# A change to a kernel

A Trainium2 kernel in raw Bass. Each change is traced through the code before it is run; then its result is given, and at the end why.

## The inputs

From the reference program:

~~~python
D_MODEL = 1024
BATCH = 1
SEQ = 512
DEPTH = 2
N_EVEN = (DEPTH + 1) // 2
N_ODD = DEPTH // 2
M_WIDTH = D_MODEL // 2
M_HEADS = 4
M_HEAD_DIM = M_WIDTH // M_HEADS
M_CONV = 4
QKV_BLOCK = 4
M_CHUNK = 64
S_WIDTH = D_MODEL // 2
S_GROUP = 16
S_GROUPS = S_WIDTH // S_GROUP
S_STATE = 64
DT_MIN = 1e-3
DT_MAX = 1e-1
IN_EVEN = 2 * M_WIDTH + S_WIDTH
MIX_EVEN = M_WIDTH + S_WIDTH
H_EXPAND = 128
H_HEADS = D_MODEL // H_EXPAND
H_WIDTH = H_HEADS * H_EXPAND
H_CHUNK = 64
IN_ODD = 4 * H_WIDTH
D_FF = -(-8 * D_MODEL // (3 * 256)) * 256
EPS = 1e-6
GRID_W = 64
CHUNK = 128
Q_BLOCK = 128
N_HEADS = 8
N_KV_HEADS = 2
HEAD_DIM = 64
GQA_GROUP = N_HEADS // N_KV_HEADS
ATTN_WIDTH = N_HEADS * HEAD_DIM
KV_WIDTH = N_KV_HEADS * HEAD_DIM
SG_HEADS = 8
SG_HEAD_DIM = 64
SG_WIDTH = SG_HEADS * SG_HEAD_DIM
MIX_WIDTH = ATTN_WIDTH + SG_WIDTH
IN_WIDTH = ATTN_WIDTH + 2 * KV_WIDTH + 2 * SG_WIDTH
D_FF_2 = 2816
CONV_W = 3
ROPE_THETA = 10000.0
_drawn_inputs = setup_inputs
def setup_inputs(seed=0):
    out = dict(first_inputs(seed))
    for name, value in second_inputs(seed + 1).items():
        if name != "x":
            out[name + "_2"] = value
    return out
def setup_inputs(seed=0):
    import zlib
    import numpy as np
    out = dict(_drawn_inputs(seed))
    spreads = {}
    factors = {'ab_conv_b': 3.871,
     'ab_a_re': 8.0,
     'ab_b_glu': 8.0,
     'c_lb_raw': 7.497,
     'q_norm_g_2': 7.096,
     'k_norm_g_2': 7.112,
     'sg_norm_g_2': 6.507,
     'sg_b_2': 3.343,
     'conv_b_2': 5.971}
    for name, (base, spread) in spreads.items():
        noise = np.random.default_rng([zlib.crc32(name.encode()), seed]).standard_normal(out[name].shape)
        drawn = base * np.exp(spread * noise) if base else spread * noise
        out[name] = __import__('jax').numpy.asarray(drawn.astype(out[name].dtype))
    for name, factor in factors.items():
        out[name] = (out[name] * factor).astype(out[name].dtype)
    return out
~~~

## The kernel

This version passes the check below. Parts that the changes do not touch are left out, as marked.

~~~python
from contextlib import ExitStack, contextmanager
import numpy as np
import concourse.bass as bass
from concourse import mybir
F32 = mybir.dt.float32
F32R = mybir.dt.float32r
ALU = mybir.AluOpType
ACT = mybir.ActivationFunctionType
AX = mybir.AxisListType
P = 128
SEQ = 512
D = 1024
KD = D // P
TT = SEQ // P
D_FF = 2816
KF = D_FF // P
# ... lines 17 to 23 stand in the diff
BY_VECTOR = tuple(u for u in range(UNITS) if u % 5 in (1, 3))
AB_ORDER = (0, 1, 2, 3, 8, 9, 10, 11, 4, 5, 6, 7)
PARTNERS = (4, 0, 1, 2, 3)
# ... lines 27 to 43 left out
GROUPS, GW, STATE = 32, 16, 64
# ... lines 45 to 48 left out
HEAD = 64
# ... lines 50 to 57 left out
def plan_rows():
    at = 0
    for name, count in (("norm", 64), ("attn_norm", 16), ("ffn_norm", 16), ("conv_w", 16), ("conv_b", 4),
                        ("mh_gain", 4), ("skip", 4), ("s5_d", 4),
                        ("b_glu", 4), ("lb_raw", 16), ("c_gain", 8), ("attn_gain", 8), ("sg_gain", 8),
# ... lines 63 to 97 left out
class Count:
    def __init__(self):
        self.seen, self.shift = {}, {}
    def __call__(self, sem, by=1):
        self.seen[sem.name] = self.seen.get(sem.name, 0) + by
        return self.now(sem)
    def now(self, sem):
        value = self.seen.get(sem.name, 0)
        return value if sem.name not in self.shift else self.shift[sem.name] + value
    @contextmanager
    def loop(self, eng, times, per):
        before = dict(self.seen)
# ... lines 110 to 118 left out
def program(nc, a):
    ctx = ExitStack()
    with ctx:
# ... lines 122 to 129 left out
        def sem(name):
            return ctx.enter_context(nc.semaphore(name))
# ... lines 132 to 144 left out
        shifted, ident, ones = lead[:, 0:2 * P], lead[:, P:2 * P], lead[:, 2 * P:3 * P]
# ... lines 146 to 159 left out
        small = place("small", [P, 256])
# ... lines 161 to 164 left out
        def m(name, shape, kb, dt=F32):
            assert M0 + 1024 * kb + 4 * int(np.prod(shape[1:])) <= M1, name
            return place(name, shape, dt, at=M0 + int(1024 * kb))
# ... lines 168 to 201 left out
        s5_v = place("s5_v", [P, 16, GROUPS])
# ... lines 203 to 226 left out
        value_mean = small[:, 48:48 + TT]
        den_col, var_col, dev_col, scale_col, square_col = (
            small[:, 64 + 16 * v:80 + 16 * v].rearrange("p (h t) -> p h t", h=M_HEADS) for v in range(5))
        gate_sum = small[:, 152:152 + 96].rearrange("p (m g) -> p m g", m=12)
# ... lines 231 to 257 left out
        mixed = m("mixed", [P, SEQ], 44)
# ... lines 259 to 263 left out
        prob = tmp
        prob_t = [m("prob_t0", [P, TT, SEQ], 64), m("prob_t1", [P, TT, SEQ], 26),
                  hm("prob_t2", [P, TT, SEQ], 0), hm("prob_t3", [P, TT, SEQ], 16)]
        qk_sq = m("qk_sq", [P, 5, SEQ], 72)
        oa_parts = m("oa_parts", [P, 4, 2, SEQ], 72, F32R)
# ... lines 269 to 279 stand in the diff
        head_dev = small[:, 64:64 + 40]
        head_scale = small[:, 152:152 + 40]
        gate_dev = small[:, 104:104 + 32]
# ... lines 283 to 289 stand in the diff
        us_dram = nc.dram_tensor("us_dram", [4 * P, STEP, CH], F32, kind="Internal").ap()
        ys_dram = nc.dram_tensor("ys_dram", [4 * P, STEP, CH], F32, kind="Internal").ap()
        bank_free = [sem(f"bank{b}_free") for b in range(8)]
# ... lines 293 to 306 left out
        inv_ready, scale_ready, pool_step, pool_part = (sem(k) for k in ("inv_ready", "scale_ready", "pool_step", "pool_part"))
# ... lines 308 to 319 left out
        qk_squared, qk_in, qk_summed, qk_rooted, qk_inverted, qk_spread, k_turned, q_turned = (
            sem(f"qk_{k}") for k in ("squared", "in", "summed", "rooted", "inverted", "spread", "k", "q"))
# ... lines 322 to 324 left out
            sem(k) for k in ("vv_in", "sgw_turned", "sgw_copied", "vv_turned", "vv_copied", "vv_summed", "vv_rooted",
                             "vv_normal", "gate_mixed", "gated_ready"))
# ... lines 327 to 335 stand in the diff
            sem(f"lstm_{k}") for k in ("soft_ready", "tops_ready", "stab_ready", "low_row", "column_out", "top_out",
                                       "diag_ready", "weight_ready", "scored", "weighed"))
# ... lines 338 to 342 left out
        out_turned, out_ready, out_copied, out_stored = (sem(f"out_{k}") for k in ("turned", "ready", "copied", "stored"))
# ... lines 344 to 347 left out
        parts = [["ab_in", "ab_glu", "ab_out"], ["ffn1", "ffn2"], ["c_in", "c_out"], ["ffn1", "ffn2"],
# ... lines 349 to 352 left out
        N_SLABS = sum(SIZE[s] for part in parts for s in part)
        def col(name, i=0):
            c = ROWS[name] + i
            return par[:, c:c + 1]
# ... lines 357 to 366 left out
        def load_twice(queue, landed, src, first):
            r, b = first % P, first // P
            for h in range(2):
                queue.dma_start(rows[r:r + src.shape[0], b, HEAD * h:HEAD * h + HEAD], src).then_inc(landed, 16)
# ... lines 371 to 373 left out
        def _(sp):
# ... lines 375 to 399 left out
            def pairs(w, v, at):
# ... lines 401 to 455 left out
            def ffn(i):
                pairs(a["ffn_w1"][i], a["ffn_w3"][i], 0)
# ... lines 458 to 463 left out
            def conv_ffn(i):
                pairs(a["w_up_2"][i], a["w_up_2"][i], D_FF)
# ... lines 466 to 476 left out
        def _(pool):
            n = Count()
            load_rows(pool, gains_in, a["norm_g"].rearrange("l j (k p) -> (l j k) p", p=P), ROWS["norm"])
            def add_squares(sq, ring=KD):
                n(sq_ready, 1)
                for k in range(1, KD - 1):
                    pool.wait_ge(sq_ready, n(sq_ready))
                    if k > 1:
                        pool.wait_ge(pool_step, n(pool_step))
# ... lines 486 to 507 stand in the diff
                pool.wait_ge(top_ready, n(top_ready))
                nc.gpsimd.tensor_scalar(shift[:, c:c + 1], top_score[:, c:c + 1], -1.0, head_scale[:, k:k + 1],
                                        ALU.mult, ALU.mult).then_inc(max_ready, 1)
            pool.wait_ge(raw_full[RING - 1], 16)
            for key, name in (("attn_norm_g_2", "attn_norm"), ("ffn_norm_g_2", "ffn_norm"), ("ab_conv_b", "conv_b"),
                              ("ab_mh_gain", "mh_gain"), ("ab_skip", "skip"), ("ab_d", "s5_d"), ("ab_b_glu", "b_glu"),
                              ("c_lb_raw", "lb_raw"), ("c_g_gain", "c_gain"), ("attn_out_g_2", "attn_gain"),
# ... lines 515 to 544 left out
            for i in range(2):
# ... lines 546 to 550 left out
                for h in range(8):
                    pool.dma_start(sgb[HEAD * (h % 2):HEAD * (h % 2) + HEAD, h // 2],
                                   a["sg_b_2"][i, h].partition_broadcast(HEAD)).then_inc(late_in, 16)
                pool.wait_ge(qk_in, i + 1)
                for place_, j in enumerate(PARTNERS):
                    moved = qk_moved[place_ % 2]
                    if place_ >= 2:
                        pool.wait_ge(moved, n.now(moved))
                    if place_ == 4:
                        pool.wait_ge(q_roped, 4 * i + 1)
                    for r in range(8):
                        to, at_ = (P // 8) * r, (P // 8) * (r ^ 1)
# ... lines 563 to 579 stand in the diff
            n = Count()
            at = {"slab": 0, "bank": 0}
            def take(b):
                pe.wait_ge(bank_free[b], n(bank_free[b]))
                return bank[b]
            def product(hi, lo, slabs, tiles, last=None, halfway=None, turn_at=KD // 2, each=None):
                for _ in range(tiles):
                    out = take(at["bank"] % RING)
                    kt = 0
                    for many in slabs:
                        s = at["slab"] % RING
                        pe.wait_ge(lo_done, n(lo_done))
                        for k in range(many):
                            if last and kt == sum(slabs) - 1:
                                pe.wait_ge(*last)
# ... lines 595 to 608 left out
            def products(hi, lo, slabs, tiles, last=None):
                times = tiles // RING
                per = [(lo_done, RING * len(slabs))] + [(bank_free[b], 1) for b in range(RING)]
                if times == 1:
                    product(hi, lo, slabs, RING, last)
                    return
                with n.loop(pe, times, per):
                    product(hi, lo, slabs, RING, last)
                at["slab"] += (times - 1) * RING * len(slabs)
                at["bank"] += (times - 1) * RING
            def spin(out, times):
                for _ in range(times):
                    nc.tensor.matmul(out[:, 0:P], ident, ident, start=True, stop=True)
# ... lines 622 to 684 left out
            for t in range(TT + 1):
# ... lines 686 to 691 left out
                if t == 1:
                    pe.wait_ge(gains_in, 16 * row_dmas[gains_in])
                    nc.tensor.transpose(take(7)[:, 0:GAINS], rows[0:GAINS, 0], ident[0:GAINS, 0:GAINS]).then_inc(gains_turned, 1)
# ... lines 695 to 717 left out
            def turn_rows():
# ... lines 719 to 721 left out
                for b in range(ROW_BLOCKS):
                    r, c = block_rows(b), P * (b % 4)
                    nc.tensor.transpose(outs[b // 4][:, c:c + r], rows[0:r, b], ident[0:r, 0:r]).then_inc(par_turned, 1)
            def project():
# ... lines 726 to 729 left out
                nc.tensor.transpose(take(3)[:, 0:2 * GROUPS], s5_rows[:], ident[0:2 * GROUPS, 0:2 * GROUPS]).then_inc(s5_rows_turned, 1)
# ... lines 731 to 852 left out
            def tops(h):
                out = take(TOP_BANKS[h])
                nc.tensor.matmul(out[:], ident[0:M_HEADS, h:h + 1].to_broadcast([M_HEADS, P]), rowv[:, 3], start=True, stop=True).then_inc(top_out, 1)
# ... lines 856 to 1011 left out
            def gated(i):
# ... lines 1013 to 1058 left out
                def mix(j):
# ... lines 1060 to 1063 left out
                    for t in range(TT):
                        for hh in range(2):
                            mm = nc.tensor.matmul(out[HEAD * hh:HEAD * hh + HEAD, t * P:(t + 1) * P],
                                                  vv_tok[:, t, (2 * j + hh) * HEAD:(2 * j + hh + 1) * HEAD],
                                                  sgw_t[:, 2 * j + hh], start=True, stop=True)
# ... lines 1069 to 1076 left out
                def values(j, t):
                    b = VALUE_BANKS[i][j % 2]
# ... lines 1079 to 1082 left out
                    q = slice(t * P, (t + 1) * P)
                    for s in range(TT):
                        for h in (2 * j, 2 * j + 1):
                            r = HEAD * (h % 2)
                            mm = nc.tensor.matmul(out[r:r + HEAD, q], v_tok[:, s, HEAD * (h // 4):HEAD * (h // 4) + HEAD],
                                                  prob_t[h % 4][:, s, q], start=(s == 0), stop=(s == TT - 1))
                    if t == TT - 1:
                        mm.then_inc(head_done, 1)
                def turn_values():
                    out = take(5)
                    pe.wait_ge(v_in, n(v_in))
# ... lines 1094 to 1117 stand in the diff
                    if u == 1:
                        turn_values()
                    j, piece = (u - TT - 1) // (2 * TT), (u - TT - 1) % (2 * TT)
                    if j == 3:
                        values(3, piece)
                    elif j >= 0 and piece % 2:
# ... lines 1124 to 1132 stand in the diff
                first = at["bank"]
                def half(out, s, k0, k, hi, lo):
                    for w, v in ((w_hi, hi), (w_lo, hi), (w_hi, lo)):
# ... lines 1136 to 1141 left out
                for k in range(4):
                    pe.wait_ge(ua_split, n(ua_split))
# ... lines 1144 to 1148 left out
                pe.wait_ge(ua_summed, n(ua_summed))
                pe.wait_ge(oa_summed, n(oa_summed))
                for v, term in enumerate((ua_sum, oa_sum)):
# ... lines 1152 to 1155 left out
                for k in range(4):
                    pe.wait_ge(oa_split, n(oa_split))
                    for out, s in zip(outs, slots):
                        mm = half(out, s, 0, k, oa_hi, oa_lo)
                        if k == 3:
                            mm.then_inc(slab_done, 1)
                    if k == 1:
                        spreads = take(7), take((first + GROUP) % RING)
                        pe.wait_ge(inv_ready, n(inv_ready))
                        for v, out in enumerate(spreads):
                            for t in range(TT):
                                mm = nc.tensor.transpose(out[:, t * P:(t + 1) * P],
                                                         part_inv[:, TT * v + t:TT * v + t + 1].to_broadcast([P, P]), ident)
# ... lines 1169 to 1188 left out
            pe.wait_ge(x_ready, KD * (1 + len(parts)))
# ... lines 1190 to 1196 left out
        def _(act):
            n = Count()
            at = {"split": 0, "bank": 0}
            def split():
                if at["split"] < N_SLABS:
                    s = at["split"] % RING
                    act.wait_ge(raw_full[s], n(raw_full[s], 16))
                    nc.scalar.activation(w_hi[:, s], w_raw[:, s], ACT.Copy).then_inc(hi_done, 1)
# ... lines 1205 to 1223 left out
            def keep(k):
                act.wait_ge(x_raw_turned, k + 1)
                nc.scalar.activation(x[:, k], bank[k][:], ACT.Copy).then_inc(x_ready, 1)
                act.drain().then_inc(bank_free[k], 1)
            def high_of_normal(k):
                act.wait_ge(x_hat_turned, k + 1)
                nc.scalar.activation(h_hi[:, k], bank[4 + k % 4][:], ACT.Copy, scale=col("norm", k)).then_inc(h_high, 1)
# ... lines 1231 to 1237 left out
            def leave(y, sq, slabs, gain):
                first = at["bank"]
                load_root()
                for k in range(KD):
# ... lines 1242 to 1245 left out
                    nc.scalar.activation(sq[:, k], bank[b][:], ACT.Square).then_inc(sq_ready, 1)
                    if k < KD - 1:
                        split()
                    nc.scalar.activation(y[:, k], bank[b][:], ACT.Copy, scale=col("norm", gain + k)).then_inc(bank_free[b], 1)
# ... lines 1250 to 1256 left out
            def project():
                v = [s5_v[:, i] for i in range(16)]
                def main_in(t):
                    slab()
                    b = turned_bank()
                    nc.scalar.activation(xm[:, t], bank[b][:], ACT.Copy).then_inc(bank_free[b], 1)
# ... lines 1263 to 1302 left out
                for i in range(GROUPS // 4):
                    act.wait_ge(prep["pe_to_scalar"], n(prep["pe_to_scalar"]))
                    nc.scalar.activation(s5_in[:, 4 * i:4 * i + 4], bank[4 + i % 4][:].rearrange("p (g w) -> p g w", g=4),
                                         ACT.Copy).then_inc(bank_free[4 + i % 4], 1)
# ... lines 1307 to 1313 left out
                for j in range(STEP):
                    act.wait_ge(prep["pe_to_scalar"], n(prep["pe_to_scalar"]))
                    nc.scalar.activation(s5_conv[:, :, j], bank[5 + j % 3][:].rearrange("p (g w) -> p g w", g=GROUPS),
                                         ACT.Copy).then_inc(bank_free[5 + j % 3], 1)
# ... lines 1318 to 1327 left out
            def s5_core():
                for i in range(4):
                    act.wait_ge(s5["pe_to_scalar"], n(s5["pe_to_scalar"]))
                    nc.scalar.activation(s5_state[:, i], bank[4 + i][:].rearrange("p (g c) -> p g c", g=8),
                                         ACT.Copy).then_inc(s5["scalar_to_pe"], 1)
                for t in (2, 3):
                    gate_in(t)
                for i in range(4):
                    act.wait_ge(s5["pe_to_scalar"], n(s5["pe_to_scalar"]))
                    nc.scalar.activation(ys_step[:, 8 * i:8 * i + 8], bank[i][:].rearrange("p (g c) -> p g c", g=8),
                                         ACT.Copy).then_inc(bank_free[i], 1)
                act.drain().then_inc(ys_ready, 1)
            def lstm_gates():
# ... lines 1341 to 1347 left out
                nc.scalar.activation(r[3], r[2], ACT.Exp, scale=-1.0).then_inc(scalar_step, 1)
# ... lines 1349 to 1352 left out
            def s5_gelu():
# ... lines 1354 to 1360 left out
                for k in range(4):
# ... lines 1362 to 1364 left out
                    nc.scalar.activation(h_hi[:, k], ys[:, k], ACT.Copy).then_inc(mix_high, 1)
            def s5_glu():
                def gated_high(t):
                    act.wait_ge(mix_in, n(mix_in))
                    nc.scalar.activation(h_hi[:, 4 + t], gated_ys[:, t], ACT.Copy).then_inc(mix_high, 1)
                nc.scalar.activation(warm[:], eps[:], ACT.Sigmoid)
                for t in range(4):
                    b = GLU_BANKS[t]
                    act.wait_ge(slab_done, n(slab_done))
                    nc.scalar.activation(gate[:, t], bank[b][:], ACT.Sigmoid, bias=col("b_glu", t)).then_inc(bank_free[b], 1)
# ... lines 1375 to 1379 left out
            def lstm_heads():
# ... lines 1381 to 1406 left out
                def high(h):
                    act.wait_ge(mix_in, n(mix_in))
                    nc.scalar.activation(h_hi[:, h], lstm_v[:, h % 2], ACT.Copy).then_inc(mix_high, 1)
# ... lines 1410 to 1412 left out
                nc.scalar.activation(rowv[:, 5], rowv[:, 4], ACT.Exp, scale=-1.0).then_inc(low_row, 1)
# ... lines 1414 to 1418 left out
                for k in range(2):
                    nc.scalar.activation(xc[:, k], xc[:, k], ACT.Copy, scale=col("skip", k)).then_inc(skip_ready, 1)
                root(0)
                for k in range(2, 4):
                    nc.scalar.activation(xc[:, k], xc[:, k], ACT.Copy, scale=col("skip", k)).then_inc(skip_ready, 1)
# ... lines 1424 to 1447 left out
            def enter(gain):
                for k in range(KD):
                    act.wait_ge(x_ready, n(x_ready))
                    nc.scalar.activation(h_hi[:, k], x[:, k], ACT.Copy, scale=col(gain[0], gain[1] + k)).then_inc(h_high, 1)
                    nc.scalar.activation(sq_in[:, k], x[:, k], ACT.Square).then_inc(sq_ready, 1)
# ... lines 1453 to 1464 left out
            def c():
# ... lines 1466 to 1473 left out
                def turn(gemm, mixer):
                    if gemm:
                        sigmoid(0)
                    if mixer:
                        act.wait_ge(hgrn["pe_to_scalar"], n(hgrn["pe_to_scalar"]))
                        nc.scalar.activation(c_it[:].rearrange("p t w -> p (t w)"), bank[4][:], ACT.Copy).then_inc(bank_free[4], 1)
                        act.wait_ge(hgrn["pe_to_scalar"], n(hgrn["pe_to_scalar"]))
                        nc.scalar.activation(c_kt[:].rearrange("p t w -> p (t w)"), bank[7][:], ACT.Copy).then_inc(bank_free[7], 1)
# ... lines 1482 to 1485 left out
                    if mixer:
                        act.wait_ge(hgrn["pe_to_scalar"], n(hgrn["pe_to_scalar"]))
                        nc.scalar.activation(c_o[:], bank[5][:], ACT.Square).then_inc(hgrn["scalar_to_pe"], 1)
                    if gemm:
# ... lines 1490 to 1494 left out
                        nc.scalar.activation(tmp[:, 1], c_d[:], ACT.Exp, scale=-1.0).then_inc(hgrn["scalar_to_vector"], 1)
                        slab()
                    if mixer:
                        act.wait_ge(hgrn["pe_to_scalar"], n(hgrn["pe_to_scalar"]))
                        nc.scalar.activation(tmp[:, 2], bank[6][:], ACT.Ln, bias=eps[:, 0:1], scale=1.0 / P).then_inc(scalar_step, 1)
                        act.wait_ge(scalar_step, n(scalar_step))
                        nc.scalar.activation(tmp[:, 2], tmp[:, 2], ACT.Exp, scale=-0.5).then_inc(hgrn["scalar_to_vector"], 1)
# ... lines 1502 to 1510 left out
            def gated(i):
                if i == 0:
                    enter(("attn_norm", 0))
                for t in IN_ORDER:
# ... lines 1515 to 1524 left out
                    if t < 5:
                        nc.scalar.activation(qk_sq[:, t], bank[b][:], ACT.Square).then_inc(qk_squared, 1)
                        nc.scalar.activation(qa[:, t], bank[b][:], ACT.Copy, scale=col("q_norm" if t < 4 else "k_norm", i))\
# ... lines 1528 to 1533 left out
                    for j in {12: (0, 1), 13: (2,), 6: (3,)}.get(t, ()):
                        act.wait_ge(q_roped, n(q_roped))
                        for hh in range(2):
                            r = slice(HEAD * hh, HEAD * hh + HEAD)
                            nc.scalar.activation(q_parts[r, 2 * j + hh], qa[r, j], ACT.Copy).then_inc(q_high, 1)
                    if t == 13:
                        act.drain().then_inc(vv_in, 1)
                    if t == 6:
                        for v in range(2):
                            act.wait_ge(sgw_turned, n(sgw_turned))
                            nc.scalar.activation(sgw_t[:, 4 * v:4 * v + 4].rearrange("p h w -> p (h w)"), bank[6 + v][:],
                                                 ACT.Copy).then_inc(bank_free[6 + v], 1)
                        act.drain().then_inc(sgw_copied, 1)
                    if t == 7:
                        for v in range(TT):
                            act.wait_ge(vv_turned, n(vv_turned))
                            nc.scalar.activation(prob_t[0][:, v], bank[4 + v][:], ACT.Square)
                            nc.scalar.activation(vv_tok[:, v], bank[4 + v][:], ACT.Copy).then_inc(bank_free[4 + v], 1)
                        act.drain().then_inc(vv_copied, 1)
                    if t == 9:
                        act.wait_ge(vv_summed, n(vv_summed))
                        nc.scalar.activation(gate_dev, gate_dev, ACT.Sqrt, bias=eps[:, 0:1], scale=1.0 / HEAD).then_inc(vv_rooted, 1)
                def exps(u):
                    c = 2 * (5 * (u % TT) + u // TT // 2) + u // TT % 2
                    if u >= 4:
                        act.wait_ge(prob_turned, UNITS * i + u - 3)
                    act.wait_ge(max_ready, n(max_ready))
                    at_ = u % (4 * TT)
                    b = SCORE_BANKS[i][u % 3]
                    nc.scalar.activation(prob[:, u % 4], bank[b][:], ACT.Exp, bias=shift[:, u % 4:u % 4 + 1],
                                         scale=head_scale[:, c:c + 1], accum_out=total[:, at_:at_ + 1]).then_inc(exp_ready, 1)
                    if u >= UNITS - LOOK:
                        act.drain().then_inc(bank_free[b], 1)
                def gated_high(j):
# ... lines 1568 to 1575 stand in the diff
                for u in range(UNITS):
                    if u + 2 < UNITS:
                        exps(u + 2)
                    h, t = u // TT, u % TT
                    if u not in BY_VECTOR:
                        act.wait_ge(prob_turned, UNITS * i + u + 1)
                        nc.scalar.activation(prob_t[h % 4][:, :, t * P:(t + 1) * P],
                                             bank[6 + u % 2][:].rearrange("p (s w) -> p s w", s=TT),
                                             ACT.Copy).then_inc(bank_free[6 + u % 2], 1)
                        act.drain().then_inc(copied_by_scalar, 1)
                    if u == 1:
                        act.wait_ge(v_turned, n(v_turned))
                        nc.scalar.activation(v_tok[:].rearrange("p t w -> p (t w)"), bank[5][:], ACT.Copy).then_inc(bank_free[5], 1)
# ... lines 1589 to 1596 stand in the diff
                nc.scalar.activation(part_dev, bank[7][:, 0:2 * TT], ACT.Sqrt, bias=eps[:, 0:1], scale=1.0 / (4 * P))\
                    .then_inc(std_ready, 1)
                stay(1, ("ffn_norm", 8 * i), sq_w)
            def stay(slabs, gain, sq, ring=KD):
                if slabs > 1:
                    load_root()
                for k in range(KD):
# ... lines 1604 to 1607 left out
                    nc.scalar.activation(h_hi[:, k], x[:, k], ACT.Copy, scale=col(gain[0], gain[1] + k)).then_inc(h_high, 1)
                    if k >= ring:
                        act.wait_ge(pool_step, n.now(pool_step) + max(1, k - ring))
                    nc.scalar.activation(sq[:, k % ring], x[:, k], ACT.Square).then_inc(sq_ready, 1)
                at["bank"] += KD
                deviation()
            def conv_ffn(i):
                first = at["bank"]
                base = i * 8 * KF
                def body(j):
                    for p in range(2):
                        for v in range(2):
# ... lines 1620 to 1622 left out
                            nc.scalar.activation(tmp[:, 2 * p + v], bank[(first + 2 * p + v) % RING][:], ACT.Identity,
                                                 scale=col_at("up_conv", k + 2 * KF), bias=col_at("up_conv", k + 6 * KF))\
# ... lines 1625 to 1631 left out
                else:
                    def last(_):
                        for _ in range(RING * 3):
                            slab()
                    turns(2, RING * 3, last)
                    at["bank"] += KD
            for v, key in enumerate(("ab_a_re", "ab_a_im")):
                for h in range(2):
                    act.dma_start(s5_rows[GROUPS * v:GROUPS * v + GROUPS, HEAD * h:HEAD * h + HEAD], a[key][0]).then_inc(s5_rows_in, 16)
# ... lines 1641 to 1643 left out
            for t in range(TT):
                act.wait_ge(x_in[t], 16)
                nc.scalar.activation(x_sq[:], x_tok[:, t], ACT.Square, accum_out=x_ssq[:, t:t + 1]).then_inc(scalar_step, 1)
# ... lines 1647 to 1663 left out
            for t in range(TT):
                b = 5 + 2 * t % 4
                act.wait_ge(out_turned, n(out_turned, 2))
                nc.scalar.activation(out_tok[:, t, 512:1024], bank[b][:], ACT.Copy).then_inc(bank_free[b], 1)
                act.drain().then_inc(out_copied, 1)
        @block.vector
        def _(dve):
            n = Count()
            at = {"split": 0, "bank": 0}
            def split():
                if at["split"] < N_SLABS:
                    s = at["split"] % RING
                    dve.wait_ge(hi_done, n(hi_done))
                    nc.vector.tensor_tensor(w_lo[:, s], w_raw[:, s], w_hi[:, s].bitcast(F32), ALU.subtract).then_inc(lo_done, 1)
# ... lines 1678 to 1689 left out
            def step(ins):
                ins.then_inc(vector_step, 1)
                n(vector_step)
            def settle(s=vector_step):
                dve.wait_ge(s, n.now(s))
            def own(ins, s):
                ins.then_inc(s, 1)
                n(s)
            def flag(s):
                dve.drain().then_inc(s, 1)
# ... lines 1700 to 1708 left out
            def inverse():
                dve.wait_ge(std_ready, n(std_ready))
                nc.vector.reciprocal(inv[:], dev[:]).then_inc(inv_ready, 1)
# ... lines 1712 to 1763 left out
            def s5_prepare():
# ... lines 1765 to 1838 left out
                for m_ in (1, 2, 4):
                    def last(t):
# ... lines 1841 to 2019 left out
            def lstm_heads():
# ... lines 2021 to 2063 left out
                def scale(h):
# ... lines 2065 to 2071 left out
                def head_out(h):
                    v, b = lstm_v[:, h % 2], TURN_BANKS[h]
                    dve.wait_ge(head_turned, n(head_turned))
                    dve.wait_ge(skip_ready, h + 1)
                    stt(v, bank[b][:], col("mh_gain", h), xc[:, h], ALU.mult, ALU.add)
                    flag(bank_free[b])
                    own(nc.vector.tensor_tensor(v, v, zs[:, h], ALU.mult), mix_in)
                def head_low(h):
                    dve.wait_ge(mix_high, n(mix_high))
                    own(nc.vector.tensor_tensor(h_lo[:, h], lstm_v[:, h % 2], h_hi[:, h].bitcast(F32), ALU.subtract), h_ready)
# ... lines 2082 to 2163 left out
            def ffn(i):
                first = at["bank"]
                def body(j, before=None):
                    for p in range(2):
# ... lines 2168 to 2171 left out
                        dve.wait_ge(slab_done, n.now(slab_done))
# ... lines 2173 to 2176 left out
                        dve.wait_ge(slab_done, n.now(slab_done))
# ... lines 2178 to 2194 left out
            def c():
# ... lines 2196 to 2201 left out
                def scale_bank(t):
                    dve.wait_ge(slab_done, n.now(slab_done))
                    own(nc.vector.tensor_tensor(bank_of[t][:], bank_of[t][:], inv_all, ALU.mult), bank_scaled)
                def turn(gemm, mixer, before=None):
# ... lines 2206 to 2237 left out
                    if gemm is not None:
# ... lines 2239 to 2261 left out
                        dve.wait_ge(slab_done, n.now(slab_done))
# ... lines 2263 to 2289 left out
            def gated(i):
# ... lines 2291 to 2297 left out
                def low_of_q(j):
                    dve.wait_ge(q_high, n(q_high, 2))
# ... lines 2300 to 2312 left out
                for place_, j in enumerate(PARTNERS):
# ... lines 2314 to 2323 left out
                    if j == 1:
# ... lines 2325 to 2327 left out
                        own(nc.vector.tensor_tensor(qa[:, 4], qa[:, 4], bank[4][:], ALU.mult), k_turned)
# ... lines 2329 to 2344 left out
                for t in range(TT):
                    step(nc.vector.tensor_reduce(gate_dev[:, 8 * t:8 * t + 8], prob_t[0][:, t].rearrange("p (h d) -> p h d", h=8),
# ... lines 2347 to 2350 left out
                def gate_inverse():
                    dve.wait_ge(vv_rooted, n(vv_rooted))
                    settle()
                    step(nc.vector.reciprocal(gate_dev, gate_dev))
                def gate_normal(t):
                    settle()
                    tt(vv_tok[:, t].rearrange("p (h d) -> p h d", h=8), vv_tok[:, t].rearrange("p (h d) -> p h d", h=8),
                       gate_dev[:, 8 * t:8 * t + 8].unsqueeze(2).to_broadcast([P, 8, HEAD]), ALU.mult)
                    if t == TT - 1:
                        flag(vv_normal)
                def last_tile():
                    dve.wait_ge(slab_done, n(slab_done))
                    b = at["bank"] % RING
                    own(nc.vector.tensor_tensor(va[:], bank[b][:], inv_all, ALU.mult), v_in)
                    flag(bank_free[b])
                    at["bank"] += 1
                def maxima(u):
# ... lines 2368 to 2393 stand in the diff
                                                       ALU.mult, ALU.subtract), ua_split)
                for u in range(LOOK):
                    maxima(u)
                gate_inverse()
                gate_normal(0)
                last_tile()
                for u in range(UNITS):
                    if u in BY_VECTOR:
                        h, t = u // TT, u % TT
                        dve.wait_ge(prob_turned, UNITS * i + u + 1)
                        own(nc.vector.tensor_copy(prob_t[h % 4][:, :, t * P:(t + 1) * P],
                                                  bank[6 + u % 2][:].rearrange("p (s w) -> p s w", s=TT)), copied_by_vector)
                        flag(bank_free[6 + u % 2])
                    if u + LOOK < UNITS:
                        maxima(u + LOOK)
                    if u + 1 < TT:
# ... lines 2410 to 2417 stand in the diff
                        stt(mixed[:].rearrange("p (c w) -> p c w", c=TT), bank[5][:].rearrange("p (c w) -> p c w", c=TT),
                            col("sg_norm", 4 * i + j), sgb[:, j].unsqueeze(1).to_broadcast([P, TT, P]), ALU.mult, ALU.add)
                        settle()
                        flag(bank_free[5])
# ... lines 2422 to 2438 stand in the diff
                spare = (first + GROUP) % RING
                dve.wait_ge(std_ready, n(std_ready))
                nc.vector.reciprocal(part_inv, part_dev).then_inc(inv_ready, 1)
                flag(bank_free[7])
                dve.wait_ge(scale_ready, n(scale_ready))
                step(nc.vector.tensor_copy(inv_ua[:], bank[7][:]))
                step(nc.vector.tensor_copy(inv_oa[:], bank[spare][:]))
# ... lines 2446 to 2450 left out
                for k in range(KD):
# ... lines 2452 to 2461 left out
                    own(nc.vector.tensor_tensor(x[:, k], x[:, k], t0, ALU.add), x_ready)
# ... lines 2463 to 2469 left out
            def add_result(slabs, gain):
# ... lines 2471 to 2473 left out
                for k in range(KD):
# ... lines 2475 to 2477 left out
                    own(nc.vector.tensor_tensor(x[:, k], x[:, k], bank[b][:], ALU.add), x_ready)
# ... lines 2479 to 2487 left out
            def conv_ffn(i):
                first = at["bank"]
                base = i * 8 * KF
                def body(j, before=None):
                    for p in range(2):
                        for v in range(2):
# ... lines 2494 to 2499 left out
                            dve.wait_ge(slab_done, n.now(slab_done))
# ... lines 2501 to 2506 left out
                            ins = nc.vector.scalar_tensor_tensor(c_[:, 0:SEQ - 1], bank[b][:, 1:SEQ],
                                                                 col_at("up_conv", k + 4 * KF), c_[:, 0:SEQ - 1], ALU.mult, ALU.add)
                            if v == 0:
                                ins.then_inc(dve_for_act, 1)
# ... lines 2511 to 2586 left out
~~~

## The check

Each version is built for the chip and then run in the instruction-level simulator with its race detector on. The run must end, and the outputs must be finite and agree with the reference within bounds. A version can fail by a data race, a semaphore race, a deadlock, NaN or inf, wrong values, a read of memory that it has not written, or a refusal by the build. The simulator fills memory that was never written with NaN and refuses most reads of bytes that still belong to an earlier tile.

## Change 1, to the kernel above

~~~diff
--- before.py
+++ after.py
@@ -17,7 +17,7 @@
 EPS = 1e-6
 UNITS = 8 * TT
 MIX_AT = (4, 6, 8, 10)
-SHARE_AT = (12, 20, 28)
+HEAD_AT = (12, 20, 28)
 SCORE_BANKS = ((2, 3, 4), (0, 1, 4))
 VALUE_BANKS = ((0, 1), (2, 3))
 LOOK = 3
@@ -269,11 +269,11 @@
         oa_hi, oa_lo = oa_parts[:, :, 0], oa_parts[:, :, 1]
         ua_hi = m("ua_hi", [P, 4, SEQ], 0, F32R)
         ua_lo = m("ua_lo", [P, 4, SEQ], 8, F32R)
-        oa = m("oa", [P, SEQ], 16)
+        oa_sq = m("oa_sq", [P, SEQ], 16)
+        diag = s5_v[:].rearrange("p v g -> p (v g)").rearrange("p (b q) -> p b q", b=4)
         ua_sum = sq_sum
         oa_sum = m("oa_sum", [P, SEQ], 46)
         part_sq = m("part_sq", [P, SEQ], 54)
-        share_all = mixed
         inv_ua = m("inv_ua", [P, SEQ], 48)
         inv_oa = m("inv_oa", [P, SEQ], 50)
         sq_w = m("sq_w", [P, KD, SEQ], 18)
@@ -283,7 +283,6 @@
         top_score = small[:, 136:140]
         shift = small[:, 140:144]
         total = small[:, 192:208]
-        share = small[:, 208:224]
         part_dev = small[:, 224:232]
         part_inv = small[:, 232:240]
         bank = [ctx.enter_context(nc.psum_tensor(f"bank{b}", [P, 512], F32)) for b in range(8)]
@@ -327,9 +326,9 @@
         score_ready, top_ready, max_ready, exp_ready, prob_turned, head_done = (
             sem(k) for k in ("score_ready", "top_ready", "max_ready", "exp_ready", "prob_turned", "head_done"))
         copied_by_scalar, copied_by_vector = sem("prob_copied_by_scalar"), sem("prob_copied_by_vector")
-        q_roped, q_high, share_ready, share_spread = (sem(k) for k in ("q_roped", "q_high", "share_ready", "share_spread"))
-        ua_high, ua_split, ua_summed, oa_ready, oa_high, oa_split, oa_squared, oa_summed = (
-            sem(k) for k in ("ua_high", "ua_split", "ua_summed", "oa_ready", "oa_high", "oa_split", "oa_squared", "oa_summed"))
+        q_roped, q_high, diag_made, oa_added = (sem(k) for k in ("q_roped", "q_high", "diag_made", "oa_added"))
+        ua_high, ua_split, ua_summed, oa_high, oa_split, oa_squared, oa_summed = (
+            sem(k) for k in ("ua_high", "ua_split", "ua_summed", "oa_high", "oa_split", "oa_squared", "oa_summed"))
         laid_out, conv_done, xc_ready, value_out, gates_out, proj_out, proj_in = (
             sem(f"lstm_{k}") for k in ("laid_out", "conv_done", "xc_ready", "value_out", "gates_out", "proj_out", "proj_in"))
         soft_ready, tops_ready, stab_ready, low_row, column_out, top_out, diag_ready, weight_ready, scored, weighed = (
@@ -486,22 +485,32 @@
                     nc.gpsimd.tensor_tensor(sq_sum[:], sq[:, 0] if k == 1 else sq_sum[:], sq[:, k % ring], ALU.add)\
                         .then_inc(pool_step if k < KD - 2 else sum_ready, 1)
                 n(sq_ready, 1)
-            def add_parts(ready, parts, total, summed, squared=None):
+            def add_parts(ready, parts, total, summed):
                 for j, part in enumerate(parts):
                     pool.wait_ge(ready, n(ready))
                     square = total if j == 0 else part_sq
                     ins = nc.gpsimd.tensor_tensor(square[:], part, part, ALU.mult)
-                    done = squared or pool_part
-                    ins.then_inc(done, 1)
-                    n(done)
+                    ins.then_inc(pool_part, 1)
+                    n(pool_part)
                     if j:
-                        pool.wait_ge(done, n.now(done))
+                        pool.wait_ge(pool_part, n.now(pool_part))
                         last = nc.gpsimd.tensor_tensor(total[:], total[:], part_sq[:], ALU.add)
                         if j == len(parts) - 1:
                             last.then_inc(summed, 1)
                         else:
                             last.then_inc(pool_part, 1)
                             pool.wait_ge(pool_part, n(pool_part))
+                    yield
+            def share_diagonal(u):
+                pool.wait_ge(exp_ready, n(exp_ready))
+                at_ = u % (4 * TT)
+                nc.gpsimd.tensor_tensor(diag[:, u % 4], ident, total[:, at_:at_ + 1].to_broadcast([P, P]), ALU.divide).then_inc(diag_made, 1)
+            def add_heads():
+                for j in range(4):
+                    pool.wait_ge(oa_squared, n(oa_squared))
+                    if j:
+                        last = nc.gpsimd.tensor_tensor(oa_sum[:], oa_sum[:], oa_sq[:], ALU.add)
+                        last.then_inc(oa_summed if j == 3 else oa_added, 1)
                     yield
             def negated_top(u):
                 c, k = u % 4, 2 * (5 * (u % TT) + u // TT // 2) + u // TT % 2
@@ -563,17 +572,21 @@
                         pool.dma_start(tmp[to:to + P // 8, place_ % 4], qa[at_:at_ + P // 8, j]).then_inc(moved, 16)
                     n(moved, 16 * 8)
                 gates = add_parts(gated_ready, [ua[:, j] for j in range(4)], ua_sum, ua_summed)
-                pairs = add_parts(oa_ready, [oa[:]] * 4, oa_sum, oa_summed, oa_squared)
+                heads = add_heads()
                 for u in range(LOOK):
                     negated_top(u)
+                for u in range(2):
+                    share_diagonal(u)
                 for u in range(UNITS):
+                    if u + 2 < UNITS:
+                        share_diagonal(u + 2)
                     if u + LOOK < UNITS:
                         negated_top(u + LOOK)
                     if u - 1 in MIX_AT:
                         next(gates)
-                    if u - 2 in SHARE_AT:
-                        next(pairs)
-                next(pairs)
+                    if u - 1 in HEAD_AT:
+                        next(heads)
+                next(heads)
                 add_squares(sq_w)
         @block.tensor
         def _(pe):
@@ -1094,24 +1107,16 @@
                     for t in range(TT):
                         mm = nc.tensor.transpose(out[:, t * P:(t + 1) * P], va[:, t * P:(t + 1) * P], ident)
                     mm.then_inc(v_turned, 1)
-                def spread_share(j):
-                    out = take(5)
-                    pe.wait_ge(share_ready, n(share_ready))
-                    for t in range(TT):
-                        for hh in range(2):
-                            c = 8 * (j % 2) + TT * hh + t
-                            mm = nc.tensor.matmul(out[HEAD * hh:HEAD * hh + HEAD, t * P:(t + 1) * P],
-                                                  share[:, c:c + 1].to_broadcast([P, HEAD]), ident, start=True, stop=True)
-                    mm.then_inc(share_spread, 1)
                 pe.wait_ge(q_turned, n(q_turned))
                 for u in range(LOOK):
                     scores(u)
                 product(h_hi, h_lo, [KD], 1)
                 for u in range(UNITS):
                     out = take(6 + u % 2)
-                    pe.wait_ge(exp_ready, n(exp_ready))
+                    pe.wait_ge(diag_made, n(diag_made))
                     for s in range(TT):
-                        mm = nc.tensor.transpose(out[:, s * P:(s + 1) * P], prob[:, u % 4, s * P:(s + 1) * P], ident)
+                        mm = nc.tensor.matmul(out[:, s * P:(s + 1) * P], prob[:, u % 4, s * P:(s + 1) * P], diag[:, u % 4],
+                                              start=True, stop=True)
                     mm.then_inc(prob_turned, 1)
                     if u + LOOK < UNITS:
                         scores(u + LOOK)
@@ -1124,9 +1129,6 @@
                         values(j, piece // 2)
                     if u in MIX_AT:
                         mix(MIX_AT.index(u))
-                    if u in SHARE_AT:
-                        spread_share(SHARE_AT.index(u))
-                spread_share(3)
                 values(3, TT - 1)
                 merge()
             def merge():
@@ -1568,8 +1570,12 @@
                     act.wait_ge(gated_ready, n(gated_ready))
                     nc.scalar.activation(ua_hi[:, j], ua[:, j], ACT.Copy, scale=col("sg_gain", 4 * i + j)).then_inc(ua_high, 1)
                 def head_high(j):
-                    act.wait_ge(oa_ready, n(oa_ready))
-                    nc.scalar.activation(oa_hi[:, j], oa[:], ACT.Copy, scale=col("attn_gain", 4 * i + j)).then_inc(oa_high, 1)
+                    b = VALUE_BANKS[i][j % 2]
+                    act.wait_ge(head_done, n(head_done))
+                    nc.scalar.activation(oa_hi[:, j], bank[b][:], ACT.Copy, scale=col("attn_gain", 4 * i + j)).then_inc(oa_high, 1)
+                    if j > 1:
+                        act.wait_ge(oa_added, n(oa_added))
+                    nc.scalar.activation(oa_sq[:] if j else oa_sum[:], bank[b][:], ACT.Square).then_inc(oa_squared, 1)
                 exps(0)
                 slab()
                 exps(1)
@@ -1589,8 +1595,8 @@
                         act.drain().then_inc(v_copied, 1)
                     if u - 3 in MIX_AT:
                         gated_high(MIX_AT.index(u - 3))
-                    if u - 2 in SHARE_AT:
-                        head_high(SHARE_AT.index(u - 2))
+                    if u - 1 in HEAD_AT:
+                        head_high(HEAD_AT.index(u - 1))
                 load_root()
                 head_high(3)
                 act.wait_ge(stat_ready, n(stat_ready))
@@ -2368,26 +2374,13 @@
                     c = u % 4
                     dve.wait_ge(score_ready, n(score_ready))
                     own(nc.vector.tensor_reduce(top_score[:, c:c + 1], bank[SCORE_BANKS[i][u % 3]][:], AX.X, ALU.max), top_ready)
-                def shares(j):
-                    b = slice(8 * (j % 2), 8 * (j % 2) + 8)
-                    dve.wait_ge(exp_ready, UNITS * i + 2 * TT * (j + 1))
-                    own(nc.vector.reciprocal(share[:, b], total[:, b]), share_ready)
-                def keep_share(j):
-                    dve.wait_ge(share_spread, n(share_spread))
-                    step(nc.vector.tensor_copy(share_all[:], bank[5][:]))
-                    flag(bank_free[5])
-                def head_out(j):
-                    dve.wait_ge(head_done, n(head_done))
-                    if j:
-                        dve.wait_ge(oa_squared, n(oa_squared))
-                    settle()
-                    b = VALUE_BANKS[i][j % 2]
-                    own(nc.vector.tensor_tensor(oa[:], bank[b][:], share_all[:], ALU.mult), oa_ready)
-                    flag(bank_free[b])
                 def head_low(j):
                     dve.wait_ge(oa_high, n(oa_high))
-                    own(nc.vector.scalar_tensor_tensor(oa_lo[:, j], oa[:], col("attn_gain", 4 * i + j), oa_hi[:, j].bitcast(F32),
-                                                       ALU.mult, ALU.subtract), oa_split)
+                    b = VALUE_BANKS[i][j % 2]
+                    own(nc.vector.scalar_tensor_tensor(oa_lo[:, j], bank[b][:], col("attn_gain", 4 * i + j),
+                                                       oa_hi[:, j].bitcast(F32), ALU.mult, ALU.subtract), oa_split)
+                    dve.wait_ge(oa_squared, n(oa_squared))
+                    flag(bank_free[b])
                 def gated_low(j):
                     dve.wait_ge(ua_high, n(ua_high))
                     own(nc.vector.scalar_tensor_tensor(ua_lo[:, j], ua[:, j], col("sg_gain", 4 * i + j), ua_hi[:, j].bitcast(F32),
@@ -2410,8 +2403,6 @@
                         gate_normal(u + 1)
                     if u == MIX_AT[-1] + 6:
                         split()
-                    if u + 2 in SHARE_AT:
-                        shares(SHARE_AT.index(u + 2))
                     if u - 1 in MIX_AT:
                         j = MIX_AT.index(u - 1)
                         dve.wait_ge(gate_mixed, n(gate_mixed))
@@ -2422,17 +2413,9 @@
                         own(nc.vector.tensor_tensor(ua[:, j], ua[:, j], mixed[:], ALU.mult), gated_ready)
                     if u - 5 in MIX_AT:
                         gated_low(MIX_AT.index(u - 5))
-                    if u - 1 in SHARE_AT:
-                        keep_share(SHARE_AT.index(u - 1))
-                    if u - 2 in SHARE_AT:
-                        head_out(SHARE_AT.index(u - 2))
-                    if u - 3 in SHARE_AT:
-                        head_low(SHARE_AT.index(u - 3))
-                shares(3)
-                keep_share(3)
-                head_out(3)
+                    if u - 2 in HEAD_AT:
+                        head_low(HEAD_AT.index(u - 2))
                 head_low(3)
-                n(oa_squared)
                 add_merged(("ffn_norm", 8 * i))
             def add_merged(gain):
                 first = at["bank"]
~~~

### Trace

1. Hunks in order.
 - `SHARE_AT` becomes `HEAD_AT`, same values (12, 20, 28).
 - `oa` becomes `oa_sq` at 16 KiB. `diag` is a view of `s5_v`. `share_all` and `share` go.
 - Semaphores `share_ready`, `share_spread`, `oa_ready` go; `diag_made`, `oa_added` come.
 - Pool: `add_parts` loses `squared`; `share_diagonal` and `add_heads` are new, and the unit loop calls them.
 - PE: `spread_share` (bank 5) goes; the transpose of `prob` becomes a matmul against `diag`; the wait is on `diag_made`.
 - Scalar: `head_high` reads the value bank twice, writing `oa_hi` and `oa_sq` or `oa_sum`.
 - Vector: `shares`, `keep_share`, `head_out` go; `head_low` reads the value bank and frees it.

2. Algebra and shapes. `s5_v` is [P, 16, 32], so 512 floats per partition, and `(b q)` with b=4 gives four [P, 128] blocks. The new product has `prob[:, u % 4, s * P:(s + 1) * P]` (queries by keys) as stationary operand. By the Trainium skill's TensorE page the result is lhsT.T @ rhs, so out[key, query] = prob[query, key] / total[query]. That is the layout of the old transpose with the softmax share folded in. `values` then gives normalised heads, so `share_all` may be dropped. `total` is a sum of exponentials including the row maximum's, so the divisor is positive and finite. The four matmuls write disjoint columns of one bank with `start=True` and none accumulates later, so clearing the bank's bits does no harm.

3. Operands of `share_diagonal`. Pool reads `ident` and `total`, and writes `diag`; `s5_v` and `small` come from `place`, not from `psum_tensor`. `ident` served the PE long before. `total[:, at_]` comes from `accum_out` in `exps(u)`, whose instruction increments `exp_ready`, and Pool waits `n(exp_ready)`. The only remaining operand question is `ALU.divide` on this engine. The Trainium skill does not say; no printed line closes it either way.

4. Is a `diag` slot rewritten too early? Slot 0 is written at u=0 and again at u=4. `share_diagonal(4)` needs the fifth `exp_ready`; `exps(4)` first waits `prob_turned >= UNITS*i + 1`, so PE has finished with slot 0. Units 28 to 31 follow the same rule. `total` slot 0 is rewritten by `exps(16)`, after `prob_turned` reached 13, which requires `diag_made` for unit 0. The older `s5_v` uses belong to the earlier ab part; a possible hidden overlay is in omitted lines.

5. Score banks. PE used to wait `exp_ready(u)` and then issue `scores(u + LOOK)` into the same one of three banks. It now waits `diag_made(u)`, which Pool increments only after waiting on `exp_ready(u)`. The exponential's read of the bank is therefore complete by a chain. The last three banks are still freed by `if u >= UNITS - LOOK`.

6. Progress, first trips. Pool does `negated_top` 0..2, `share_diagonal` 0 and 1, then at u=0 `share_diagonal(2)` and `negated_top(3)`. Scalar does `exps` 0 and 1, then 2 at its u=0; `max_ready` for 2 was given before Pool's loop. PE's u=0 needs diagonal 0, already made. At Pool u=k, `share_diagonal(k+2)` needs `exps(k+2)`, whose maximum was negated at Pool u=k-1. No cycle there. At u=5 Pool waits for the gate of `mix` 0; Vector u=5 needs `score_ready(8)`, which PE issues after diagonal 5, made at Pool u=3. This closes.

7. Progress around a head. `j = (u-5)//8` and odd pieces put `values(0, 3)` at PE u=12, giving `head_done` = 1. Scalar u=13 runs `exps(15)`, whose maximum Pool negated at u=12, then `head_high(0)`. Pool u=13 makes diagonal 15 and negates 16 before waiting for `oa_squared` = 1. Vector u=14 runs `head_low(0)`. PE takes that bank again for head 2 at u=22, after Vector u=14. Head 1's bank is freed at Vector u=22, before head 3 starts at u=29. At the end, PE's `values(3, TT - 1)`, Scalar's `head_high(3)`, Vector's `head_low(3)` and Pool's final `next(heads)` follow one another without a backward wait.

8. Counts. Pool `add_heads`: j=0 only waits and yields; j=1 and j=2 increment `oa_added`; j=3 increments `oa_summed`. Scalar waits `oa_added` at j=2 for 1 and j=3 for 2; in the second call for 3 and 4. Pool and Vector each count `oa_squared` four times per call, so dropping the spare `n(oa_squared)` balances. `oa_high` and `oa_split` stay at four. Bank 5's takes and frees both lose four. Each value bank still gets one `flag(bank_free[b])` per head.

9. Sum buffers. Scalar writes `oa_sum` at j=0 and `oa_sq` at j=1; Pool adds after the second `oa_squared`. At j=2 Scalar waits for that add before overwriting `oa_sq`. Does Pool's j=2 add read `oa_sum` before its j=1 add landed? Pool's wait for `oa_squared` 3 follows a square issued after Scalar's `oa_added` wait, so the first add is complete. The j=3 case uses `oa_added` 2 likewise. `oa_sq` spans 16 to 18 KiB, `sq_w` starts at 18, `oa_sum` spans 46 to 48 beside `mixed` at 44: no overlap among these.

10. Freeing the value bank. Vector reads it into `oa_lo`, waits `oa_squared`, then `flag` drains and increments `bank_free[b]`. Scalar's two reads are covered by `oa_high` and `oa_squared`, so PE cannot overwrite under a reader.

11. Can Scalar and Vector touch that bank together? `oa_high` fires after the copy; Scalar then issues `ACT.Square` on `bank[b]` while Vector, waiting only for `oa_high`, reads `bank[b]`. Nothing orders these two reads; for j=0 the square follows at once. The Trainium skill's PSUM page says that two engines in one bank and quadrant collide on silicon, reads against reads included. As memory accesses they are two reads, with no write between, so neither changes what the other should get. A detector of conflicting accesses has no write to report; one modelling the silicon collision would report it. This remains the open exposure.

12. Weighing. Values, counts, slots and progress close. The riskiest new access is Vector's `bank[b]` read in `head_low` beside Scalar's square; only its reuse is closed, by `dve.wait_ge(oa_squared, n(oa_squared))` ahead of `flag(bank_free[b])`. A read-read bank conflict is the likeliest failure, with a refusal of the Pool divide behind it. Since the pair holds no write, the forecast is that the version passes, with a real reserve for B.

Verdict before the run: it passes the check (chance of passing: 66 in 100).

### Result

The version was refused by the build.

~~~text
AssertionError: tensor_tensor on nc.gpsimd: divide with in0 dt.float32, in1 dt.float32 and out dt.float32 has no Pool-engine datapath: with a floating-point out the Pool engine runs only pow, or add, subtract and mult on floating-point inputs (neuron-cc: NCC_IBIR766 "the Pool engine only supports pow/add/subtract/mult for float TensorTensor", or NCC_IXCG966 / NCC_IXCG083 when in0 is a 32- or 64-bit integer); use nc.vector.tensor_tensor
  line 2567, in kernel: program(nc, aps)
  line 475, in program: @block.gpsimd
  line 579, in _: share_diagonal(u)
  line 507, in share_diagonal: nc.gpsimd.tensor_tensor(diag[:, u % 4], ident, total[:, at_:at_ + 1].to_broadcast([P, P]), ALU.divide).then_inc(diag_made, 1)
~~~

## Trying a fix

Step 3 left this question open. The message answers it: `share_diagonal` asks `nc.gpsimd.tensor_tensor` for `ALU.divide` on float32, and the Pool engine runs only pow, add, subtract and mult there. The repair must supply the reciprocal by pow, then multiply `ident` by it. No other printed line divides on Pool.

~~~diff
--- before.py
+++ after.py
@@ -284,4 +284,6 @@
         shift = small[:, 140:144]
         total = small[:, 192:208]
+        share = small[:, 208:212]
+        minus_one = small[:, 212:213]
         part_dev = small[:, 224:232]
         part_inv = small[:, 232:240]
@@ -327,5 +329,6 @@
             sem(k) for k in ("score_ready", "top_ready", "max_ready", "exp_ready", "prob_turned", "head_done"))
         copied_by_scalar, copied_by_vector = sem("prob_copied_by_scalar"), sem("prob_copied_by_vector")
-        q_roped, q_high, diag_made, oa_added = (sem(k) for k in ("q_roped", "q_high", "diag_made", "oa_added"))
+        q_roped, q_high, diag_made, oa_added, share_ready = (
+            sem(k) for k in ("q_roped", "q_high", "diag_made", "oa_added", "share_ready"))
         ua_high, ua_split, ua_summed, oa_high, oa_split, oa_squared, oa_summed = (
             sem(k) for k in ("ua_high", "ua_split", "ua_summed", "oa_high", "oa_split", "oa_squared", "oa_summed"))
@@ -505,5 +508,11 @@
                 pool.wait_ge(exp_ready, n(exp_ready))
                 at_ = u % (4 * TT)
-                nc.gpsimd.tensor_tensor(diag[:, u % 4], ident, total[:, at_:at_ + 1].to_broadcast([P, P]), ALU.divide).then_inc(diag_made, 1)
+                c = u % 4
+                if u == 0:
+                    nc.gpsimd.memset(minus_one, -1.0).then_inc(share_ready, 1)
+                    pool.wait_ge(share_ready, n(share_ready))
+                nc.gpsimd.tensor_tensor(share[:, c:c + 1], total[:, at_:at_ + 1], minus_one, ALU.pow).then_inc(share_ready, 1)
+                pool.wait_ge(share_ready, n(share_ready))
+                nc.gpsimd.tensor_tensor(diag[:, c], ident, share[:, c:c + 1].to_broadcast([P, P]), ALU.mult).then_inc(diag_made, 1)
             def add_heads():
                 for j in range(4):
~~~

Pow and mult are both on the message's list, and the total is positive. Pool waits `share_ready` between its dependent writes and reads. A `share` slot returns after four units, when `exp_ready` already implies the old diagonal was used. The columns are those the old `share` held. One semaphore comes back. The remaining risks are the shared read of the value bank by Scalar and Vector, which the build refusal may have hidden, and unprinted overlays of `s5_v`. Chance of passing: 73 in 100.

The patched version failed with a data race.

~~~text
PsumBankConflict: PSUM bank conflict (core 0): DVE READ(bank0) and the earlier Activation READ(bank0) both use PSUM bank 0, partitions 0-31, and nothing orders them: the earlier instruction is Activation instruction #742 and engine DVE is only synchronized with Activation instructions through #741. Two engines may not access one 2048-byte PSUM bank within the same 32-partition quadrant at the same time, reads included and whether or not their bytes overlap (here partitions 0-127 on Activation and 0-127 on DVE): the bank is one single-ported RAM per partition and the hardware does not arbitrate. On trn2 the NEFF runs to completion and NRT reports TRAINIUM_NC_ERROR_TYPE_PSUM_COLLISION (NRT_EXEC_COMPLETED_WITH_ERR, code 1004), a colliding read can return corrupted data and a colliding Activation or DVE write is mostly dropped; measured for every pairing of a PE write, an Activation read or write and a DVE read or write in one block, clean across quadrants and across banks. Order the two with a semaphore wait, or put them on different banks. (neuron-cc's scheduler fences such pairs, in a
~~~

### A second try, on top of the first

The first fault is gone: the build accepted pow and mult on Pool. The refusal had hidden the exposure that step 11 named. The message, cut at its end, sets a DVE read of bank 0 against Activation instruction #742 on the same bank, with DVE synchronised through #741 only. In `head_high(j)`, the copy into `oa_hi` increments `oa_high`, and the `ACT.Square` after it reads `bank[b]` again. The change's `head_low(j)` waits only for `oa_high` before reading that bank, and waits for `oa_squared` afterwards, just before `flag(bank_free[b])`. Thus #741 is likely the copy and #742 the square. The repair can put Vector's read behind both Scalar reads. Moving the existing wait ahead of the read does so for all four heads and both value banks, with no count changed.

~~~diff
--- before.py
+++ after.py
@@ -2387,7 +2387,7 @@
                     dve.wait_ge(oa_high, n(oa_high))
                     b = VALUE_BANKS[i][j % 2]
+                    dve.wait_ge(oa_squared, n(oa_squared))
                     own(nc.vector.scalar_tensor_tensor(oa_lo[:, j], bank[b][:], col("attn_gain", 4 * i + j),
                                                        oa_hi[:, j].bitcast(F32), ALU.mult, ALU.subtract), oa_split)
-                    dve.wait_ge(oa_squared, n(oa_squared))
                     flag(bank_free[b])
                 def gated_low(j):
~~~

Vector now reads the value bank only after Scalar's copy and square, and the bank is still freed after all three reads. Vector's sequence waited for `oa_squared` at this place already, and the square needs only earlier `oa_added` increments from Pool, never `oa_split`, so no cycle appears. What remains is a later fault in the second call or in the merge, where unprinted lines reuse these buffers and banks. Chance of passing: 85 in 100.

The patched version passed the check.

The run confirms both patches together, in the simulator and not on a chip. They cure the refusal and the bank conflict. Given up are Pool's single divide and the overlap of Vector's read with Scalar's square.

The second forecast says that the square "needs only earlier `oa_added` increments from Pool". It also follows the `head_done` wait in `head_high`, and `oa_added` is waited for only where `j > 1`. The first forecast says that the repair "must supply the reciprocal by pow". Pow is one way: the removed `shares` took the reciprocal on Vector, which is another.

## Why change 1 failed

The rule comes from the build's message: Pool's float `tensor_tensor` has no divide. Before the change, `shares` took the reciprocal on Vector, and the printed Pool `tensor_tensor` calls used only add and mult.

The second fault rests on the Trainium skill's PSUM page: two engines may not use one bank and quadrant at the same time, even when both only read. Before the change Scalar read `oa` in SBUF, and of these two engines only Vector read the value bank, in `head_out`.

On a chip. The build refuses this version, so no program exists and nothing reaches a chip.

The trace in hindsight. Step 3 singled out the right question, "`ALU.divide` on this engine", and left it open. Step 12 is the step that fails: it ranked "a refusal of the Pool divide" behind a bank conflict, and then forecast a pass because the pair of reads holds no write. Either fault alone was enough to fail the version.

The printed code gave warning of the first. The Pool `tensor_tensor` calls in `add_squares` and `add_parts` use only add and mult, `negated_top` multiplies, and the removed `shares` took its reciprocal on `nc.vector`. That raises the suspicion; the message states the rule.

Step 11 found the second fault in full, and said that a detector modelling the silicon collision would report it. The refusal hid it until the first try had removed the divide; then the check did report it. The patched version has `dve.wait_ge(oa_squared, n(oa_squared))` ahead of Vector's read. Step 10 holds: that wait already guarded the bank's reuse, but at its old place it did not separate the two readers. The patched version ran to its end, which bears out the progress argued in steps 6 and 7 for that version only.

To carry over. When a change moves float arithmetic onto `nc.gpsimd.tensor_tensor`, check the ALU operation against what the builder accepts there: pow, or add, subtract and mult on floating-point inputs. A refusal by the build comes before any run, so it hides whatever the run would have reported. Two engines that read one PSUM bank within the same 32-partition quadrant need an order between them, even when neither writes.
